# A change to a kernel

A Trainium2 kernel in raw Bass. Each change is traced through the code before it is run; then its result is given, and at the end why.

## The inputs

From the reference program:

~~~python
D_MODEL = 1024
BATCH = 1
SEQ = 512
DEPTH = 1
D_MIX = D_MODEL
MLSTM_WIDTH = D_MIX // 2
N_MLSTM_HEADS = 4
HEAD_DIM = MLSTM_WIDTH // N_MLSTM_HEADS
POOL_WIDTH = D_MIX - MLSTM_WIDTH
POOL_WINDOWS = (2, 4, 8, 16)
N_POOL_GROUPS = len(POOL_WINDOWS)
POOL_GROUP_DIM = POOL_WIDTH // N_POOL_GROUPS
CONV_WIDTH = 4
CHUNK = 64
D_FF = 2816
EPS = 1e-6
OFF_QK = 0
OFF_V = 2 * MLSTM_WIDTH
OFF_O = 3 * MLSTM_WIDTH
OFF_G = 4 * MLSTM_WIDTH
OFF_P = OFF_G + 2 * N_MLSTM_HEADS
D_IN_PROJ = OFF_P + POOL_WIDTH
kernel_name = "hymba_mlstm_pool_macaron"
_drawn_inputs = setup_inputs
def setup_inputs(seed: int = 0) -> dict:
    key = jax.random.key(seed)
    ks = jax.random.split(key, 24)
    nrm = lambda k, shape, scale: jax.random.normal(k, shape, jnp.float32) * scale
    gain = lambda k, shape: 1.0 + 0.1 * jax.random.normal(k, shape, jnp.float32)
    col_scale = jnp.ones((D_IN_PROJ,), jnp.float32).at[OFF_G:OFF_P].set(0.1)
    w_in = nrm(ks[5], (DEPTH, D_MODEL, D_IN_PROJ), D_MODEL ** -0.5) * col_scale
    b_i = nrm(ks[6], (DEPTH, N_MLSTM_HEADS), 0.1)
    b_f = jnp.linspace(3.0, 6.0, N_MLSTM_HEADS, dtype=jnp.float32)[None, :] + nrm(ks[7], (DEPTH, N_MLSTM_HEADS), 0.1)
    return {
        "x": nrm(ks[0], (BATCH, SEQ, D_MODEL), 1.0),
        "ffn1_norm": gain(ks[1], (DEPTH, D_MODEL)),
        "ffn1_w_gate": nrm(ks[2], (DEPTH, D_MODEL, D_FF), D_MODEL ** -0.5),
        "ffn1_w_up": nrm(ks[3], (DEPTH, D_MODEL, D_FF), D_MODEL ** -0.5),
        "ffn1_w_down": nrm(ks[4], (DEPTH, D_FF, D_MODEL), D_FF ** -0.5),
        "mix_norm": gain(ks[8], (DEPTH, D_MODEL)),
        "w_in": w_in,
        "b_gates": jnp.concatenate([b_i, b_f], axis=-1),
        "conv_w": nrm(ks[9], (DEPTH, CONV_WIDTH, 2 * MLSTM_WIDTH), CONV_WIDTH ** -0.5),
        "conv_b": nrm(ks[10], (DEPTH, 2 * MLSTM_WIDTH), 0.01),
        "mh_norm": gain(ks[11], (DEPTH, MLSTM_WIDTH)),
        "pool_w": nrm(ks[12], (DEPTH, N_POOL_GROUPS, POOL_GROUP_DIM, POOL_GROUP_DIM), POOL_GROUP_DIM ** -0.5),
        "pool_scale": gain(ks[13], (DEPTH, POOL_WIDTH)),
        "w_out": nrm(ks[14], (DEPTH, D_MIX, D_MODEL), D_MIX ** -0.5),
        "ffn2_norm": gain(ks[15], (DEPTH, D_MODEL)),
        "ffn2_w_gate": nrm(ks[16], (DEPTH, D_MODEL, D_FF), D_MODEL ** -0.5),
        "ffn2_w_up": nrm(ks[17], (DEPTH, D_MODEL, D_FF), D_MODEL ** -0.5),
        "ffn2_w_down": nrm(ks[18], (DEPTH, D_FF, D_MODEL), D_FF ** -0.5),
        "final_norm": gain(ks[19], (D_MODEL,)),
    }
def setup_inputs(seed=0):
    import zlib
    import numpy as np
    out = dict(_drawn_inputs(seed))
    spreads = {}
    factors = {'conv_b': 24.57}
    for name, (base, spread) in spreads.items():
        noise = np.random.default_rng([zlib.crc32(name.encode()), seed]).standard_normal(out[name].shape)
        drawn = base * np.exp(spread * noise) if base else spread * noise
        out[name] = __import__('jax').numpy.asarray(drawn.astype(out[name].dtype))
    for name, factor in factors.items():
        out[name] = (out[name] * factor).astype(out[name].dtype)
    return out
~~~

## The kernel

This version passes the check below. Parts that the changes do not touch are left out, as marked.

~~~python
from contextlib import ExitStack
import numpy as np
import concourse.bass as bass
from concourse import mybir
F32 = mybir.dt.float32
F32R = mybir.dt.float32r
I32 = mybir.dt.int32
ALU = mybir.AluOpType
ACT = mybir.ActivationFunctionType
P = 128
T = 512
D = 1024
# ... lines 13 to 16 left out
TB = T // P
# ... lines 18 to 39 left out
WO_UNIT = PL_UNIT + HEADS
UPP2 = WO_UNIT + KD
DN2 = UPP2 + 2 * PLAIN[1]
# ... lines 43 to 75 left out
def build_layer(nc, weights, pool_w, x_t, vecs, consts, neg_rows, root_rows, norm_rows, out):
    ctx = ExitStack()
    with ctx:
# ... lines 79 to 97 left out
        mask = sb("mask", [P, P])
        rcol = sb("rcol", [P, TB])
        ycol = sb("ycol", [P, TB])
        tcol = sb("tcol", [P, TB])
        bcol = sb("bcol", [P, TB])
        acol = sb("acol", [P, TB])
        dcol = sb("dcol", [P, TB])
        cols = sb("cols", [P, 2 * TB * HEADS])
        emcol = sb("emcol", [P, TB * HEADS])
        em2 = sb("em2", [P, TB * HEADS])
# ... lines 108 to 110 left out
            xe_lo = ffn_only.enter_context(nc.sbuf_tensor("xe_lo", [P, 3, KH, HALF], F32R))
# ... lines 112 to 117 left out
        turned = sb("turned", [P, P])
        ps = ctx.enter_context(nc.psum_tensor("ps", [P, 8, T], F32))
        ccol, mcol = cols[:, 0:TB * HEADS], cols[:, TB * HEADS:]
# ... lines 121 to 161 left out
        ms_made, rep_made, rinv_made = sem("ms_made"), sem("rep_made"), sem("rinv_made")
# ... lines 163 to 188 left out
        norm_turned, norm_out, norm_in = sem("norm_turned"), sem("norm_out"), sem("norm_in")
# ... lines 190 to 209 left out
            h = PLACE[i] + (par if i == 4 else 0)
            s = (AFTER[p] + h // 2) % SLOTS
            at = slice((h % 2) * T, (h % 2 + 1) * T)
            return w_hi[:, s, at], w_lo[:, s, at]
        def block_of(p, j):
            return raw[:, (AFTER[p] + j // 2) % RAWS, (j % 2) * T:(j % 2 + 1) * T]
        def first_w(tensor, k):
            return tensor[:, 0:SLOTS, k * P:(k + 1) * P]
        def first_high(k):
            if k == 0:
                return zero_hi, 1
            return (first_hi, k) if k < KD - SLOTS else (hi_made, k - KD + SLOTS + 1)
        def loads_of(n):
            return n // RAWS - 1
        @block.sync
        def _(sp):
            def load(n, k):
                sp.dma_start(raw[:, k % RAWS], weights[bass.ds(n, 1)].rearrange("a p n -> p (a n)")
                             ).then_inc(raw_in[k % RAWS], 16)
            for k in range(KD):
                if k == 0:
                    sp.dma_start(x[:, k], x_t[k * P:(k + 1) * P]).then_inc(x_in[k], 16)
                sp.dma_start(first4[:, k], weights[k // 2, :, (k % 2) * T:(k % 2 + 1) * T]).then_inc(first_in[k], 16)
                if k > 0:
                    sp.dma_start(x[:, k], x_t[k * P:(k + 1) * P]).then_inc(x_in[k], 16)
            load(SLOTS, SLOTS)
            load(SLOTS + 1, SLOTS + 1)
            def load_block(p, s, j):
                n = SUP[p] + 2 * s + j // 2
                at = slice((j % 2) * T, (j % 2 + 1) * T)
                sp.dma_start(block_of(p, j), weights[bass.ds(n, 1), :, at].rearrange("a p n -> p (a n)")
                             ).then_inc(blk_in[j], 16)
            def strassen_blocks(p):
                q = AFTER[p]
                sp.wait_ge(lo_made, q - 1)
                load_block(p, 0, 0)
                load_block(p, 0, 1)
# ... lines 247 to 252 stand in the diff
                    sp.wait_ge(f_lo[1], s + SB[p])
                    load_block(p, s, 0)
                    sp.wait_ge(f_lo[4], s + SB[p])
                    load_block(p, s, 3)
                    sp.wait_ge(f_lo[2], s + SB[p])
                    load_block(p, s, 1)
                sp.wait_ge(f_lo[1], SB[p] + NSP[p])
                sp.wait_ge(f_lo[2], SB[p] + NSP[p])
                load(q, q)
                sp.wait_ge(s_made[3], SB[p] + NSP[p])
                sp.wait_ge(f_lo[4], SB[p] + NSP[p])
                load(q + 1, q + 1)
            def units(first, end):
                loops = (end - first) // RAWS
                with sp.Fori(0, loops) as it:
                    for j in range(RAWS):
                        sp.wait_ge(lo_made, it * RAWS + (first + j - RAWS + 1))
                        load(it * RAWS + (first + j), first + j)
                for n in range(first + loops * RAWS, end):
                    sp.wait_ge(lo_made, n - RAWS + 1)
                    load(n, n)
            def spread_norm(i):
                sp.wait_ge(norm_turned, i + 1)
                sp.dma_start(norm_rows[i].rearrange("(b p) -> b p", p=P), turned[0:TB]).then_inc(norm_out, 16)
                sp.wait_ge(norm_out, 16 * (i + 1))
                sp.dma_start(rinv[:], norm_rows[i:i + 1].partition_broadcast(P)).then_inc(norm_in, 16)
            units(SLOTS + RAWS, DN1)
            strassen_blocks(0)
            def spread_row(h):
                sp.dma_start(r_all[h % 2], neg_rows[h:h + 1].partition_broadcast(P)).then_inc(r_in[h % 2], 16)
            def unit(n):
                sp.wait_ge(lo_made, n - RAWS + 1)
                load(n, n)
            units(DN1 + RAWS, MIX + 6)
            spread_norm(0)
            units(MIX + 6, MIX + 15)
            sp.wait_ge(neg_made, 1)
            sp.dma_start(neg_rows, neg_m).then_inc(neg_out, 16)
            sp.wait_ge(neg_out, 16)
            spread_row(0)
            unit(MIX + 15)
            unit(MIX + 16)
            sp.wait_ge(qk_made, 2 * HEADS)
            spread_row(1)
            sp.wait_ge(e_made, 1)
            spread_row(2)
            unit(MIX + 17)
            unit(MIX + 18)
            sp.wait_ge(e_made, 2)
            spread_row(3)
            def spread_root(h):
                sp.wait_ge(turn_made, h + 1)
                sp.dma_start(root_rows[h].rearrange("(b p) -> b p", p=P), turned[0:TB]).then_inc(root_out, 16)
                sp.wait_ge(root_out, 16 * (h + 1))
                if h >= 2:
                    sp.wait_ge(hm_made, h - 1)
                sp.dma_start(root[:, h % 2], root_rows[h:h + 1].partition_broadcast(P)).then_inc(root_in[h % 2], 16)
            spread_root(0)
            unit(MIX + 19)
            spread_root(1)
            unit(MIX + 20)
            spread_root(2)
            unit(MIX + 21)
            unit(MIX + 22)
            spread_root(3)
# ... lines 318 to 331 left out
        def _(pe):
# ... lines 333 to 360 left out
                        pe.matmul(ps[:, n], weight(n, k)[1], plain_x(k, 0), start=False, stop=False)
                    pe.wait_ge(xg_made, k + 1)
                    for n in range(SLOTS):
                        mm = pe.matmul(ps[:, n], weight(n, k)[0], plain_x(k, 1), start=False, stop=False)
                        if k == KH - 1 and n == 0:
                            mm.then_inc(half_used, 1)
                pe.wait_ge(const_in, 16 * 3)
                for k in range(KD - 1, KD):
                    pe.wait_ge(xg_made, k + 1)
                    pe.wait_ge(lo_made, k - KD + SLOTS + 1)
                    mean_columns(0)
                    for n in range(SLOTS):
                        mm = three_passes(ps[:, n], *weight(n, k), plain_x(k, 0), plain_x(k, 1), False, True)
                        mm.then_inc(unit_used, 1)
            def spread_columns(dst, blocks):
                for tb in blocks:
                    mm = pe.matmul(dst[:, tb * P:(tb + 1) * P], ycol[:, tb:tb + 1].broadcast_to([P, P]), ident[:],
                                   start=True, stop=True)
                return mm
            def mean_columns(stage):
                pe.wait_ge(ssq_made, KD * (stage + 1))
                for tb in range(TB):
                    mm = pe.matmul(ps_rep[:, tb:tb + 1], ssq[:, tb * P:(tb + 1) * P],
                                   scalar_of(V_MEAN_D), start=True, stop=True)
                mm.then_inc(ms_made, 1)
            def replicate(stage):
                pe.wait_ge(col_step, STEPS * (stage + 1))
                spread_columns(ps_rep, range(TB)).then_inc(rep_made, 1)
            def turn_norm(stage):
                pe.wait_ge(col_step, STEPS * (stage + 1))
                pe.transpose(ps[0:TB, 7, 0:P], ycol[:], ident[:]).then_inc(rep_made, 1)
            def ffn_up(base, p, stage, mean_at, rep_at):
                def plain(f):
                    def before(unit):
                        def hook(k):
                            if unit == 0:
                                pe.wait_ge(xg_made, KD * stage + k + 1)
# ... lines 398 to 404 stand in the diff
                            first_units()
                        return
                    for i in range(2):
                        n = base + 2 * f + i
                        if f == 3 and i == 1:
                            pe.wait_ge(prod_made, p * FB + 1)
                        column_block(n, n, ps[:, PLAIN_BANKS[f][i]], before(2 * f + i), plain=True, halves=n == SLOTS)
                def moving(i, k):
                    if i in T_OF:
                        return xe_hi[:, T_OF[i], k], xe_lo[:, T_OF[i], k]
                    k = k + KH if i in (2, 3) else k
                    at = slice(HALF, T) if i in (3, 5) else slice(0, HALF)
                    return xg_hi[:, k, at], xg_lo[:, k, at]
                def product(i, s, par, acc, first=False):
                    pe.wait_ge(f_lo[i], s + (SB[p] + 1))
                    hi, lo = factor(i, par, p)
                    for k in range(KH):
                        at = slice(k * P, (k + 1) * P)
                        m_hi, m_lo = moving(i, k)
                        pe.matmul(acc, hi[:, at], m_hi, start=first and k == 0, stop=False, skip_group_check=True)
                        pe.matmul(acc, hi[:, at], m_lo, start=False, stop=False, skip_group_check=True)
                        mm = pe.matmul(acc, lo[:, at], m_hi, start=False, stop=k == KH - 1, skip_group_check=True)
                    mm.then_inc(p_done[i], 1)
                def last_two(s, par, steps):
                    if 3 in steps:
                        pe.wait_ge(p5_copied, s + (SB[p] + 1))
                        product(3, s, par, ps_c[par])
                    if 4 in steps:
                        pe.wait_ge(c22_made, s + (SB[p] + 1))
                        product(4, s, par, ps_b[par])
                def period(s, par, early=False, head=False):
                    if head:
                        pe.wait_ge(b11_made, 2 * (p + 1))
                        pe.wait_ge(te_made, 2 * KH * (p + 1))
                    if not early or PLAIN[p] == 4:
                        pe.wait_ge(prod_made, s + (p * FB + PLAIN[p] - 1))
                    product(1, s, par, ps_b[par], True)
                    if head and PLAIN[p] == 4:
                        pe.wait_ge(gate_scaled, p * FB + PLAIN[p])
                    if not early:
                        pe.wait_ge(c12_made, s + (SB[p] - 1))
                    product(5, s, par, ps_c[par], True)
                    if not head:
                        last_two(s - 1, 1 - par, (3,))
                    pe.wait_ge(p1_copied, s + (SB[p] + 1))
                    product(6, s, par, ps_b[par])
# ... lines 451 to 457 stand in the diff
                    pe.wait_ge(u2_copied, s + (SB[p] + 1))
                    product(7, s, par, ps_b[par])
                for f in range(PLAIN[p]):
                    plain(f)
                period(0, 0, early=True, head=True)
                period(1, 1, early=True)
                with pe.Fori(1, NSP[p] // 2) as it:
                    period(it * 2, 0)
                    period(it * 2 + 1, 1)
                last_two(NSP[p] - 1, 1, (3, 4))
            def down_block(base, p, out_stage, d, j):
                acc = ps[:, 2 + j % 2]
                pe.wait_ge(ssq_made, d + (KD * (out_stage + 1) - 1))
                for f in range(FB):
                    n = base + DN_UNITS * j + f // KD
                    if f == 0:
                        pe.wait_ge(act_made, p * FB + FB - 2)
                    if f == FB - 2:
                        pe.wait_ge(act_made, p * FB + FB)
                    if f % KD == 0:
                        pe.wait_ge(lo_made, d * DN_UNITS + (base + f // KD + 1))
                    mm = three_passes(acc, *weight(n, f % KD), act_hi[:, f], act_lo[:, f],
                                      f == 0, f == FB - 1)
                    if f % KD == KD - 1 or f == FB - 1:
                        mm.then_inc(unit_used, 1)
            def ffn_down(base, p, out_stage, loops):
                with pe.Fori(0, loops) as it:
                    for j in range(4):
                        down_block(base, p, out_stage, it * 4 + j, j)
            def last_blocks():
                def idle_matmuls():
                    for _ in range(IDLE):
                        pe.matmul(ps[:, 0, 0:P], ident[:], ident[:], start=True, stop=True)
                def mean_of_half(a):
                    blocks = range(2 * a, 2 * a + 2)
                    if a == 0:
                        pe.wait_ge(ssq_made, 4 * KD - 1)
# ... lines 495 to 529 left out
            def mixer():
                def scores(h):
# ... lines 532 to 537 left out
                    for S in range(TB):
# ... lines 539 to 545 left out
                def values(h):
                    pe.wait_ge(p_split, h + 1)
                    if h == 0:
                        pe.wait_ge(v_made, TB)
# ... lines 550 to 552 left out
                    for S in range(TB):
# ... lines 554 to 556 left out
                        three_passes(ps_num[:, S * P:T], act_hi[:, VB + S, v], act_lo[:, VB + S, v],
                                          p_hi[:, at], p_lo[:, at], S == 0, S == TB - 1)
                    pe.wait_ge(ks_made, h + 1)
                    for S in range(TB):
# ... lines 561 to 563 left out
                def head_mean(h):
                    pe.wait_ge(sqn_made, h + 1)
                    pe.wait_ge(qsq_made, h + 1)
                    for tb in range(TB):
                        mm = pe.matmul(ps_col[:, SUMW * TB + tb:SUMW * TB + tb + 1], sqn[:, tb * P:(tb + 1) * P],
                                       scalar_of(V_MEAN_H), start=True, stop=True)
                    mm.then_inc(ms_h, 1)
                def head_turn(h):
# ... lines 572 to 574 left out
                    pe.transpose(ps[0:TB, 7, 0:P], ycol[:], ident[:]).then_inc(h_turned, 1)
# ... lines 576 to 612 left out
                def mean_hook(k):
                    if k == 2:
                        mean_columns(1)
                    if k == KD - 1:
                        turn_norm(1)
                for n in range(MIX + 1, O_UNIT):
# ... lines 619 to 626 left out
                    for kk in range(2):
# ... lines 628 to 630 left out
                        for tb in range(TB):
# ... lines 632 to 635 left out
                    if i == 2:
                        pe.wait_ge(cm_made, 1)
                        pe.wait_ge(u_made, 6)
                        for what in range(2):
                            rows = arena[0:HEADS, 1 if what == 0 else 3]
                            for tb in range(TB):
# ... lines 642 to 652 left out
                        head_turn(h - 1)
                proj(4, HEADS - 1)
                proj(5, rep_of=HEADS - 1)
                proj(6)
                proj(7)
                def part(d, ks, first=False, last=False):
                    for k in ks:
                        if k >= HEADS:
                            pe.wait_ge(pmx_made, 2 * HEADS - k)
                        mm = three_passes(ps[:, 4 + d], *weight(WO_UNIT + d, k), act_hi[:, QK + k], act_lo[:, QK + k],
                                          first and k == ks[0], last and k == ks[-1])
                    if last:
                        mm.then_inc(unit_used, 1)
                pe.wait_ge(mix_made, HEADS)
                for d in range(3):
                    pe.wait_ge(lo_made, WO_UNIT + d + 1)
                    part(d, (0, 1, 2, 3), first=True)
                    if d == 0:
                        pool_mix(1)
                pool_mix(2)
                part(0, (7, 6))
                pool_mix(3)
                for ks in ((7, 6), (5,), (4,)):
                    for d in range(3):
                        if d > 0 or ks != (7, 6):
                            part(d, ks, last=ks == (4,))
                for d in range(3, KD):
                    n = WO_UNIT + d
                    if d >= 4:
                        pe.wait_ge(x_new, KD + d - 3)
                    column_block(n, n, ps[:, 4 + d % 4],
                                 m_hi=act_hi[:, QK:QK + KD], m_lo=act_lo[:, QK:QK + KD])
            pe.wait_ge(zeros_made, 1)
            for _ in range(WARMUPS):
                pe.matmul(ps_rep[:, 0:HALF], zeros[:, 0:P], zeros[:, 0:HALF], start=True, stop=True)
            pe.matmul(ps_rep[:, 0:P], zeros[:, 0:P], zeros[:, 0:P], start=True, stop=True)
            pe.wait_ge(vec_in, 16)
# ... lines 690 to 696 stand in the diff
        def _(act):
            act.dma_start(vec[:], vecs).then_inc(vec_in, 16)
            act.preload_act_table_set("silu_and_others")
            def split_hi(k, seen, loads, first=False):
                act.wait_ge(raw_in[k % RAWS], loads * 16)
                if not first:
                    act.wait_ge(unit_used, seen - (SLOTS - 1))
                if k == MIX:
                    act.activation(gate_columns(w_hi[:, k % SLOTS], 0), gate_columns(raw[:, k % RAWS], 0), ACT.Copy
                                   ).then_inc(hi_made, 1)
                else:
                    act.activation(w_hi[:, k % SLOTS], raw[:, k % RAWS], ACT.Copy).then_inc(hi_made, 1)
            def prep_x(d, stage):
                if stage == 0:
                    act.wait_ge(x_in[d], 16)
                else:
                    act.wait_ge(x_new, KD * (stage - 1) + d + 1)
                if stage < 3:
                    hi = xg_hi[:, d] if stage == 1 else plain_x(d, 0)
                    act.activation(hi, x[:, d], ACT.Copy, scale=scalar_of(V_GAIN + stage * KD + d)
                                   ).then_inc(xhi_made, 1)
            def square_x(d, stage):
                n = KD * stage + d
                if n >= 2:
                    act.wait_ge(ssq_made, n - 1)
                act.activation(sq[n % 2], x[:, d], ACT.Square).then_inc(sq_made, 1)
            def terms_first(p, k):
                if k > 0:
                    act.wait_ge(t_step, 4 * (p * KH + k))
                act.activation(b1_sb, x[:, k], ACT.Copy, scale=scalar_of(V_GAIN + 2 * p * KD + k)).then_inc(b1_made, 1)
            def terms_hi(p, k):
                act.wait_ge(t_step, 4 * (p * KH + k) + 1)
                act.activation(xg_hi[:, k, HALF:T], tt[:, 0:HALF], ACT.Copy).then_inc(t_hi_made, 1)
                act.wait_ge(t_step, 4 * (p * KH + k) + 4)
                act.activation(xe_hi[:, :, k], tt[:, HALF:].rearrange("p (a n) -> p a n", n=HALF), ACT.Copy
                               ).then_inc(t_hi_made, 1)
            def own_block(p):
                act.wait_ge(xg_made, KD * 2 * p + KH)
                act.activation(xg_hi[:, 0:KH, 0:HALF], f32(act_hi[:, XP:FB, 0:HALF]), ACT.Copy).then_inc(b11_made, 1)
                act.activation(xg_lo[:, 0:KH, 0:HALF], f32(act_lo[:, XP:FB, 0:HALF]), ACT.Copy).then_inc(b11_made, 1)
            def ffn_up(base, p, stage):
                q = AFTER[p]
                def hi_of(i, s, par):
                    if i in (5, 6, 3, 7):
                        j = {5: 1, 6: 2, 7: 3, 3: 4}[i]
                        act.wait_ge(s_made[j], s + (SB[p] + 1))
                        src = s_sum[j]
                    else:
                        j = {1: 0, 2: 1, 4: 3}[i]
                        act.wait_ge(blk_in[j], s * 16 + 16 * (SB[p] + 1))
                        src = block_of(p, j)
                    act.activation(factor(i, par, p)[0], src, ACT.Copy).then_inc(f_hi[i], 1)
                def silu(f):
                    act.wait_ge(gate_scaled, f + (p * FB + 1))
                    act.activation(g_full, g_full, ACT.Silu).then_inc(silu_made, 1)
                def act_high(f):
                    act.wait_ge(prod_made, f + (p * FB + 1))
                    hi = act_hi[:, bass.ds(f, 1)].rearrange("p a n -> p (a n)")
                    act.activation(hi, u_full, ACT.Copy).then_inc(act_hi_made, 1)
                def split_after(j):
# ... lines 757 to 762 left out
                    act.activation(w_hi[:, n % SLOTS], raw[:, n % RAWS], ACT.Copy).then_inc(hi_made, 1)
                def iteration(s, par, head=False, tail=False):
                    act.wait_ge(p_done[1], s + (SB[p] + 1))
                    act.activation(p1_sb[par], ps_b[par], ACT.Copy).then_inc(p1_copied, 1)
                    if head and p == 0:
                        act_high(PLAIN[p] - 1)
                    if not tail:
                        hi_of(1, s + 1, 1 - par)
                    act.wait_ge(p_done[5], s + (SB[p] + 1))
                    act.activation(p5_sb[par], ps_c[par], ACT.Copy).then_inc(p5_copied, 1)
                    if tail:
                        split_after(0)
                    else:
                        hi_of(5, s + 1, 1 - par)
                    if head:
                        act.wait_ge(unit_used, q)
                        hi_of(4, s + 1, 1 - par)
                    else:
                        act.wait_ge(p_done[3], s + SB[p])
                    hi_of(3, s, par)
                    act.wait_ge(p_done[6], s + (SB[p] + 1))
                    act.activation(u2_sb[par], ps_b[par], ACT.Copy).then_inc(u2_copied, 1)
                    if not tail:
                        hi_of(6, s + 1, 1 - par)
                    if not head:
                        silu(s + (PLAIN[p] - 1))
                    if not head and not tail:
                        act.wait_ge(p_done[4], s + SB[p])
                        hi_of(4, s + 1, 1 - par)
                    if not head:
                        act_high(s + (PLAIN[p] - 1))
                    if tail:
                        split_after(1)
                    else:
                        act.wait_ge(p_done[2], s + (SB[p] + 1))
                        hi_of(2, s + 1, 1 - par)
                        act.wait_ge(p_done[7], s + (SB[p] + 1))
                        hi_of(7, s + 1, 1 - par)
                if p == 0:
                    terms_first(0, 0)
                    act.wait_ge(raw_in[0], 16)
                    act.wait_ge(half_used, 1)
                    act.activation(w_hi[:, 0, 0:T], raw[:, 0, 0:T], ACT.Copy).then_inc(early_hi, 1)
                    terms_hi(0, 0)
                    terms_first(0, 1)
                    own_block(0)
                    terms_hi(0, 1)
                    terms_first(0, 2)
                    act.wait_ge(unit_used, 1)
                    act.activation(w_hi[:, 0, T:], raw[:, 0, T:], ACT.Copy).then_inc(hi_made, 1)
                    split_hi(5, 5, loads_of(5))
                    silu(0)
                    split_hi(6, 6, loads_of(6))
                    act_high(0)
                    silu(1)
                    terms_hi(0, 2)
                    terms_first(0, 3)
                    split_hi(7, 7, loads_of(7))
                    act_high(1)
                    terms_hi(0, 3)
                    silu(2)
                    act.wait_ge(unit_used, q - 3)
                    hi_of(1, 0, 0)
                    hi_of(5, 0, 0)
                    act_high(2)
                else:
# ... lines 829 to 841 stand in the diff
                    hi_of(7, 0, 0)
                    silu(PLAIN[p] - 1)
                else:
                    silu(PLAIN[p] - 1)
                    hi_of(7, 0, 0)
                    hi_of(4, 0, 0)
                    act_high(PLAIN[p] - 1)
                iteration(0, 0, head=True)
                iteration(1, 1)
                with act.Fori(1, NSP[p] // 2 - 1) as it:
                    iteration(it * 2, 0)
                    iteration(it * 2 + 1, 1)
                iteration(NSP[p] - 2, 0)
                iteration(NSP[p] - 1, 1, tail=True)
                silu(FB - 1)
                split_after(2)
                act_high(FB - 1)
                split_after(3)
            def out_blocks(base, per, stage):
                for d in range(KD):
                    for i in range(per):
                        n = base + per * d + SLOTS + i
                        if n < N_UNITS:
                            split_hi(n, n, loads_of(n))
                    if stage == 3 and d == KD - 1:
                        last_gains()
                        continue
                    prep_x(d, stage)
                    square_x(d, stage)
                    if stage == 2 and d >= KH:
                        if d == KH:
                            own_block(1)
                        else:
                            terms_hi(1, d - KH - 1)
                        terms_first(1, d - KH)
                    if stage == 3:
                        act.wait_ge(sq_made, KD * stage + d - FIRST_SQ + 1)
                        act.activation(x[:, d], x[:, d], ACT.Copy, scale=scalar_of(V_GAIN + 3 * KD + d)
                                       ).then_inc(gained, 1)
            def last_gains():
                for a in range(2):
                    at = slice(a * HALF, (a + 1) * HALF)
                    act.wait_ge(last_sq, a + 1)
                    if a == 1:
                        act.wait_ge(ms_made, 5)
                        act.activation(acol[:, 2:4], ps_rep[:, 2:4], ACT.Sqrt, bias=vec[:, V_EPS:V_EPS + 1]
                                       ).then_inc(root_made, 1)
                    act.activation(x[:, KD - 1, at], x[:, KD - 1, at], ACT.Copy,
                                   scale=scalar_of(V_GAIN + 4 * KD - 1)).then_inc(gained, 1)
                    if a == 0:
                        act.preload_act_table_set("sqrt_and_others")
            def turn_norm_out(i):
                act.wait_ge(rep_made, i + 2)
                if i >= 1:
                    act.wait_ge(root_out, 16 * HEADS)
                act.activation(turned[0:TB], ps[0:TB, 7, 0:P], ACT.Copy).then_inc(norm_turned, 1)
            def mixer():
                nxt = [MIX + SLOTS]
                def split_next():
                    split_hi(nxt[0], nxt[0], loads_of(nxt[0]))
                    nxt[0] += 1
                split_next()
                act.preload_act_table_set("natural_log_exp_and_others")
                turn_norm_out(0)
                fr = slice(32, 32 + HEADS)
                act.wait_ge(g_dve, 1)
                act.activation(arena[fr, 1], arena[fr, 0], ACT.Abs, bias=vec[fr, V_BG:V_BG + 1]).then_inc(g_act, 1)
                act.wait_ge(g_act, 1)
                act.activation(arena[fr, 1], arena[fr, 1], ACT.Exp, scale=-1.0).then_inc(g_act, 1)
                act.wait_ge(g_act, 2)
                act.activation(arena[fr, 1], arena[fr, 1], ACT.Ln, bias=ones[fr, 0:1]).then_inc(g_act, 1)
                def finish_qk(i):
                    h, is_k = i // 2, i % 2
                    act.wait_ge(conv_done, i + 1)
                    act.activation(work[:, 2 + i % 2], work[:, 2 + i % 2], ACT.Silu).then_inc(qk_silu, 1)
                    act.wait_ge(qk_silu, i + 1)
                    act.activation(act_hi[:, QK + h + HEADS * is_k], work[:, 2 + i % 2], ACT.Copy,
                                   scale=K_SCALE if is_k else 1.0).then_inc(qk_hi_made, 1)
                pending = None
                for n in range(MIX + 1, V_UNIT[2]):
                    if n in QK_UNIT:
                        i = QK_UNIT.index(n)
                        act.wait_ge(u_made, i + 1)
                        if i >= 2:
                            act.wait_ge(qk_made, i - 1)
                        b = i // 2 + HEADS * (i % 2)
                        act.activation(work[:, 2 + i % 2], work[:, i % 2], ACT.Identity,
                                       bias=scalar_of(V_CONVB + b), scale=scalar_of(V_CONVW + 4 * b + 3)
                                       ).then_inc(conv0, 1)
                    else:
                        finish_qk(pending)
                        pending = None
                    split_next()
                    if pending is not None:
                        finish_qk(pending)
                    pending = i if n in QK_UNIT else None
# ... lines 938 to 944 left out
                def weights_of(h):
# ... lines 946 to 951 left out
                    for S in range(TB - 1):
# ... lines 953 to 956 left out
                    for S in range(TB):
# ... lines 958 to 960 left out
                def probs_hi(h):
# ... lines 962 to 964 left out
                    act.activation(p_hi, probs, ACT.Copy).then_inc(p_hi_made, 1)
# ... lines 966 to 970 left out
                def square_sum(h):
# ... lines 972 to 974 left out
                    act.activation(dcol[:], ps_col[:, 0:SUMW * TB:SUMW], ACT.Square, scale=ROOT_EPS
                                   ).then_inc(qsq_made, 1)
                def turn_out(h):
# ... lines 978 to 980 left out
                    else:
                        act.wait_ge(norm_out, 16)
                    act.activation(turned[0:TB], ps[0:TB, 7, 0:P], ACT.Copy).then_inc(turn_made, 1)
                def mixed_hi(h):
                    act.wait_ge(hm_made, h + 1)
                    act.wait_ge(half_made, 1)
                    act.activation(act_hi[:, QK + h], t1[h % 2], ACT.Copy, scale=half_mh[:, h:h + 1]
                                   ).then_inc(mix_hi_made, 1)
                def pool_hi(i):
# ... lines 990 to 992 left out
                    act.activation(act_hi[:, PO + i % 2], pool_sums[i % 2][(HEADS - i) % 2], ACT.Copy).then_inc(pool_hi_made, 1)
                def pool_mixed_hi(i):
                    g = HEADS - 1 - i
                    act.wait_ge(pm_made, i + 1)
                    act.activation(act_hi[:, QK + HEADS + g], ps[:, 2 + i % 2], ACT.Copy,
                                   scale=scalar_of(V_PSC + g)).then_inc(pmx_hi, 1)
                weights_of(0)
                for tb in range(TB):
                    act.wait_ge(unit_used, V_UNIT[3] + 1)
                    act.activation(act_hi[:, VB + tb], ps[:, v_bank[tb]], ACT.Copy, scale=rcol[:, tb:tb + 1]
# ... lines 1003 to 1008 left out
                act.activation(act_hi[:, PW], arena[:, 4], ACT.Copy).then_inc(pw_hi_made, 1)
# ... lines 1010 to 1044 left out
            for k in range(KD):
                if k == 0:
                    act.wait_ge(vec_in, 16)
                else:
                    act.wait_ge(first_in[k], 16)
                    act.activation(first_w(w_hi, k), first4[:, k].rearrange("p (a n) -> p a n", n=P), ACT.Copy
# ... lines 1051 to 1056 left out
            ffn_up(UPP1, 0, 0)
# ... lines 1058 to 1060 left out
            ffn_up(UPP2, 1, 2)
            out_blocks(DN2, DN_UNITS, 3)
        @block.gpsimd
        def _(pool):
            pool.wait_ge(x_in[3], 16)
            for i, t in enumerate((ident, ones, mask)):
# ... lines 1067 to 1070 left out
            def masked_rows(h):
# ... lines 1072 to 1076 left out
                for S in range(TB):
                    at = slice(S * P, (S + 1) * P)
                    ins = pool.tensor_tensor(r_diag[:, at], r_all[h % 2][:, at], mask[:], ALU.add)
                ins.then_inc(r_diag_made, 1)
            def key_sums(h):
# ... lines 1082 to 1087 left out
                for S in (2, 3):
                    pool.wait_ge(ks_step, (TB - 2) * h + S - 1)
# ... lines 1090 to 1116 left out
        def _(dve):
# ... lines 1118 to 1141 left out
            def rsqrt(step, count, c=slice(0, TB)):
# ... lines 1143 to 1157 left out
            def inverse_rms(stage, c=slice(0, TB)):
# ... lines 1159 to 1166 left out
            def norm_spread(i):
                dve.wait_ge(norm_in, 16 * (i + 1))
            def take_rinv(stage):
                dve.wait_ge(rep_made, stage + 1)
                dve.tensor_copy(rinv[:], ps_rep).then_inc(rinv_made, 1)
                dve.wait_ge(rinv_made, 1 + stage // 2)
# ... lines 1173 to 1195 left out
            def ffn_up(base, p, stage):
# ... lines 1197 to 1217 left out
                def lo_of(i, s, par):
                    src = {1: block_of(p, 0), 2: block_of(p, 1), 4: block_of(p, 3),
                           5: s_sum[1], 6: s_sum[2], 7: s_sum[3], 3: s_sum[4]}[i]
                    hi, lo = factor(i, par, p)
                    dve.wait_ge(f_hi[i], s + (SB[p] + 1))
                    dve.tensor_tensor(lo, src, f32(hi), ALU.subtract).then_inc(f_lo[i], 1)
# ... lines 1224 to 1228 left out
                def plain_gate(f):
                    if f > 0:
                        dve.wait_ge(prod_made, p * FB + f)
                    dve.wait_ge(unit_used, base + 2 * f + 1)
                    dve.tensor_tensor(g_full, ps[:, PLAIN_BANKS[f][0]], rinv[:], ALU.mult).then_inc(gate_scaled, 1)
                def plain_product(f):
                    dve.wait_ge(silu_made, f + (p * FB + 1))
                    dve.wait_ge(unit_used, base + 2 * f + 2)
                    if f > 0:
                        dve.wait_ge(act_made, p * FB + f)
                    dve.tensor_tensor(u_full, ps[:, PLAIN_BANKS[f][1]], g_full, ALU.mult).then_inc(prod_made, 1)
# ... lines 1240 to 1262 left out
                def iteration(s, par, head=False, tail=False):
                    if not tail:
# ... lines 1265 to 1269 left out
                        lo_of(1, s + 1, 1 - par)
                        lo_of(5, s + 1, 1 - par)
                    if head:
                        lo_of(4, s + 1, 1 - par)
# ... lines 1274 to 1277 left out
                    lo_of(3, s, par)
                    if not tail:
                        lo_of(6, s + 1, 1 - par)
# ... lines 1281 to 1283 left out
                    if not head and not tail:
                        lo_of(4, s + 1, 1 - par)
                    corner_11(s, par)
                    if not head:
                        act_low(s + (PLAIN[p] - 1))
                    if not tail:
                        lo_of(2, s + 1, 1 - par)
                    corner_22(s, par)
                    if tail:
                        split_lo(q + 1, q + 1)
                    else:
                        lo_of(7, s + 1, 1 - par)
                if p == 0:
                    terms(0, 0)
                    dve.wait_ge(early_hi, 1)
                    dve.tensor_tensor(w_lo[:, 0, 0:T], raw[:, 0, 0:T], f32(w_hi[:, 0, 0:T]), ALU.subtract).then_inc(early_lo, 1)
                    terms_lo(0, 0)
                    terms(0, 1)
                    inverse_rms(stage)
                    dve.wait_ge(hi_made, SLOTS + 1)
                    dve.tensor_tensor(w_lo[:, 0, T:], raw[:, 0, T:], f32(w_hi[:, 0, T:]), ALU.subtract).then_inc(lo_made, 1)
                    terms_lo(0, 1)
                    take_rinv(stage)
                    plain_gate(0)
                    split_lo(5, 5)
                    plain_product(0)
                    plain_gate(1)
                    split_lo(6, 6)
                    terms(0, 2)
                    act_low(0)
                    plain_product(1)
                    terms_lo(0, 2)
                    split_lo(7, 7)
                    terms(0, 3)
                    act_low(1)
                    plain_gate(2)
                    terms_lo(0, 3)
                    plain_product(2)
                else:
                    inverse_rms(stage)
                    terms_lo(1, 3)
# ... lines 1325 to 1344 stand in the diff
                plain_gate(PLAIN[p] - 1)
                lo_of(7, 0, 0)
                if p == 1:
                    lo_of(4, 0, 0)
                plain_product(PLAIN[p] - 1)
                if p == 1:
                    act_low(PLAIN[p] - 1)
                iteration(0, 0, head=True)
                iteration(1, 1)
                with dve.Fori(1, NSP[p] // 2 - 1) as it:
                    iteration(it * 2, 0)
                    iteration(it * 2 + 1, 1)
                iteration(NSP[p] - 2, 0)
                iteration(NSP[p] - 1, 1, tail=True)
                gate(NSP[p] - 1, 1)
                split_lo(q + 2, q + 2)
                product(NSP[p] - 1, 1)
                act_low(FB - 1)
                split_lo(q + 3, q + 3)
                clear_squares(stage + 1)
            def out_blocks(base, per, stage, acc_of, scaled):
                for d in range(KD if stage < 3 else KD - 1):
                    n = base + per * d
                    for i in range(per - 1):
                        if n + SLOTS + i < N_UNITS:
                            split_lo(n + SLOTS + i, n + SLOTS + i)
                    dve.wait_ge(unit_used, n + per)
                    if scaled:
                        dve.tensor_tensor(work[:, d % 2], acc_of(d), rinv[:], ALU.mult).then_inc(y_scaled, 1)
                        dve.wait_ge(y_scaled, KD * (stage == 3) + d + 1)
                        dve.scalar_tensor_tensor(x[:, d], work[:, d % 2], 0.5, x[:, d],
                                                 ALU.mult, ALU.add).then_inc(x_new, 1)
                    else:
                        dve.tensor_tensor(x[:, d], acc_of(d), x[:, d], ALU.add).then_inc(x_new, 1)
                    last_x_first = stage < 3 and d == KD - 1
                    if last_x_first:
                        dve.wait_ge(x_new, KD * (stage - 1) + d + 1)
                        split_xg(d, stage)
# ... lines 1383 to 1392 left out
            def mixer():
# ... lines 1394 to 1402 left out
                def gates_in():
# ... lines 1404 to 1408 left out
                    norm_spread(0)
# ... lines 1410 to 1465 left out
                dve.tensor_copy(cols[:], ps[:, 3, 0:2 * TB * HEADS]).then_inc(cols_made, 1)
# ... lines 1467 to 1495 left out
                def head_mean_in(h):
                    dve.wait_ge(ms_h, h + 1)
                    dve.wait_ge(hcol_step, HSTEPS * h + 1)
                    dve.scalar_tensor_tensor(acol[:], ps_col[:, SUMW * TB:SUMW * TB + TB], TINY, dcol[:],
# ... lines 1500 to 1541 left out
                for tb in range(TB):
# ... lines 1543 to 1650 left out
            ffn_up(UPP1, 0, 0)
# ... lines 1652 to 1654 left out
            ffn_up(UPP2, 1, 2)
# ... lines 1656 to 1664 left out
def kernel(**inputs):
# ... lines 1666 to 1721 left out
    norm_rows = nc.dram_tensor("norm_rows", (2, T), F32, kind="Internal").ap()
    build_layer(nc, *args, neg_rows, root_rows, norm_rows, out)
    r = run_bass_kernel_spmd(nc, [arrays], core_ids=[0])
    return np.ascontiguousarray(r.results[0]["out"].transpose(0, 3, 2, 1)).reshape(1, T, D)
~~~

## The check

Each version is built for the chip and then run in the instruction-level simulator with its race detector on. The run must end, and the outputs must be finite and agree with the reference within bounds. A version can fail by a data race, a semaphore race, a deadlock, NaN or inf, wrong values, a read of memory that it has not written, or a refusal by the build. The simulator fills memory that was never written with NaN and refuses most reads of bytes that still belong to an earlier tile.

## Change 1, to the kernel above

~~~diff
--- before.py
+++ after.py
@@ -247,6 +247,8 @@
                 sp.wait_ge(lo_made, q)
                 load_block(p, 0, 2)
                 load_block(p, 0, 3)
+                if p == 1:
+                    spread_norm(1)
                 with sp.Fori(1, NSP[p]) as s:
                     sp.wait_ge(s_made[3], s + SB[p])
                     load_block(p, s, 2)
@@ -398,7 +400,7 @@
                             if (unit, k) == mean_at:
                                 mean_columns(stage)
                             if (unit, k) == rep_at:
-                                replicate(stage)
+                                replicate(stage) if p == 0 else turn_norm(stage)
                         return hook
                     if f <= 1 and base == 0:
                         if f == 0:
@@ -451,7 +453,7 @@
                     if not head:
                         last_two(s - 1, 1 - par, (4,))
                     if head:
-                        pe.wait_ge(rinv_made, 1 + p)
+                        pe.wait_ge(rinv_made if p == 0 else norm_turned, 1 + p)
                     else:
                         pe.wait_ge(c11_made, s + SB[p])
                     product(2, s, par, ps_a, True)
@@ -690,7 +692,7 @@
             ffn_up(UPP1, 0, 0, None, (4, 1))
             ffn_down(DN1, 0, 0, KD // 4)
             mixer()
-            ffn_up(UPP2, 1, 2, (1, 2), (2, 0))
+            ffn_up(UPP2, 1, 2, (1, 2), (1, 7))
             ffn_down(DN2, 1, 2, KD // 4 - 1)
             last_blocks()
         @block.scalar
@@ -829,13 +831,14 @@
                     terms_hi(1, 3)
                     act.wait_ge(unit_used, q - 3)
                     hi_of(1, 0, 0)
+                    turn_norm_out(1)
                     hi_of(5, 0, 0)
-                    silu(0)
                 act.wait_ge(unit_used, q - 2)
                 hi_of(6, 0, 0)
+                hi_of(2, 0, 0)
                 if p == 1:
+                    silu(0)
                     act_high(0)
-                hi_of(2, 0, 0)
                 act.wait_ge(unit_used, q - 1)
                 if p == 0:
                     hi_of(4, 0, 0)
@@ -1325,20 +1328,18 @@
                 sum_1(0)
                 sum_3(0, True)
                 sum_2(0)
-                if p == 1:
-                    take_rinv(stage)
-                    plain_gate(0)
                 lo_of(1, 0, 0)
                 lo_of(5, 0, 0)
-                if p == 1:
-                    plain_product(0)
-                else:
+                if p == 0:
                     act_low(2)
                 lo_of(6, 0, 0)
                 sum_4(0, True)
                 if p == 1:
+                    norm_spread(1)
+                    plain_gate(0)
+                    lo_of(2, 0, 0)
+                    plain_product(0)
                     act_low(0)
-                    lo_of(2, 0, 0)
                 else:
                     lo_of(2, 0, 0)
                     lo_of(4, 0, 0)
~~~

### Trace

1. Hunks in order.
- SP: `spread_norm(1)` is added in `strassen_blocks(1)` after `load_block(p, 0, 3)`. It touches `turned`, `norm_rows[1]`, `rinv`, `norm_turned`, `norm_out` and `norm_in`.
- PE hook: for p = 1, `replicate(2)` (into `ps_rep`) becomes `turn_norm(2)` (into `ps[0:TB, 7, 0:P]`).
- PE head: for p = 1 the wait before product 2 into `ps_a` becomes `norm_turned >= 2`.
- PE call: `rep_at` moves from (2, 0) to (1, 7).
- ACT, p = 1: `turn_norm_out(1)` goes between `hi_of(1)` and `hi_of(5)`. `silu(0)` moves behind `hi_of(6)` and `hi_of(2)`.
- DVE, p = 1: `take_rinv` is removed. `norm_spread(1)`, `plain_gate(0)`, `lo_of(2)`, `plain_product(0)`, `act_low(0)` now follow `sum_4(0, True)`.

2. Size of `PLAIN[1]`. On ACT and DVE the p = 1 path handles only f = 0 and f = `PLAIN[p] - 1`, so `PLAIN[1]` is 2. That gives four plain units, UPP2 to UPP2+3, with q = UPP2+4 = DN2. For p = 0, f = 0, 1, 2 and `PLAIN[p] - 1` give 4, which matches q = 8 with splits 5, 6 and 7. The new `rep_at` (1, 7) is the last k of unit 1, after `mean_at` (1, 2).

3. `rep_made` counts. Stage 0 `replicate` gives 1, `turn_norm(1)` gives 2 and `turn_norm(2)` gives 3. `act.wait_ge(rep_made, i + 2)` with i = 1 asks for 3. The total is the same as before, so a later user of `rep_made` sees no shift.

4. `norm_turned`, `norm_out`, `norm_in`. Row 0 leaves them at 1, 16 and 16. The second `turned` copy brings `norm_turned` to 2, SP waits for 2, and the store brings `norm_out` to 32. SP waits `16 * (i + 1)` = 32 before the broadcast, whose completion brings `norm_in` to 32, and DVE waits for 32. Could two DMAs in flight mix on one semaphore? Each second DMA is issued only after the first has reached its full count. The Trainium skill's DMA page says that only the full count means all data landed, and these waits ask for exactly that. The `turn_out` wait `norm_out, 16` is met by the first store alone, because the second comes after `root_out` reaches 64.

5. Overwrite of `turned`. Its last readers are the four root stores. `if i >= 1: act.wait_ge(root_out, 16 * HEADS)` asks for 64, which the fourth store completes, so the read is over. Only `turned[0:TB]` is written and only those rows are read. The DRAM row exists: `norm_rows` has shape (2, T).

6. `rinv` overwritten by DMA. The old mixer values are read by DVE code. The broadcast follows `norm_turned` 2, then `rep_made` 3, then `col_step` 3·STEPS, which DVE produces in `inverse_rms(2)` after the mixer's work. The mixer's full list of `rinv` readers is left out. New readers come after `norm_spread(1)`: `plain_gate(0)` is the first. The removed `take_rinv` also held DVE on `rep_made`; its protection of `ycol` now comes through `norm_in`, which is downstream of `rep_made` 3.

7. Bank 7. `mean_columns(2)` waits `ssq_made` 24, and that needs `x_new` of d = 7, whose accumulator `ps[:, 4 + d % 4]` is bank 7. So DVE has drained it. The transpose waits for all `col_step` values, after DVE used the means. ACT reads `ps[0:TB, 7, 0:P]` and increments `norm_turned` on completion; PE waits for 2 before product 2. Can `ps_a` be bank 7? Its definition is left out, but the wait placed just there in the original indicates it shares the replicated norm's bank. The new wait releases the bank after the new reader, and `pe.transpose` to PSUM with an ACT reader is the form already used for stage 1.

8. Plain banks are now drained later. In the old order `plain_gate(0)` preceded `lo_of(1)`, and `plain_product(0)` preceded `lo_of(6)`. Now both follow `lo_of(6)`. Does a product overwrite a plain bank early? With PLAIN = 2 and `early=True`, period 0 skips the `prod_made` wait, so product 1 into `ps_b[0]` starts on `f_lo[1]`, and product 5 into `ps_c[0]` on `f_lo[5]`. The layout must be inferred. In p = 0 the first four units go to `ps[:, n]`, banks 0 to 3, so `PLAIN_BANKS[0]` and `[1]` are those four. `f == 3 and i == 1` waits for the first product, so f = 3 reuses a bank of f = 0, and f = 2 with the gate of f = 3 takes 4, 5 and 6.

9. Which banks hold `ps_b[0]` and `ps_c[0]`? In the passing code product 1 could run before `plain_product(0)` and `plain_gate(1)`, so `ps_b[0]` is not in the banks of u0, g1 or u1; likewise `ps_c[0]`. Bank g0 alone was protected by the order now removed. For p = 0 the `gate_scaled` 4 wait sits just before product 5, which fits `ps_c[0]` = gate of f = 3 (bank 6). `ps_b[0]` waits `prod_made` 3 there, which fits 4 or 5. If u3 reuses bank 0, `ps_b[0]` cannot be bank 0 either, since prod 3 would not free it. The definitions are left out, but the visible waits point away from g0. Product 6 uses `ps_b[0]` again, so it adds no bank.

10. Second period. `ps_b[1]` and `ps_c[1]` start on the second `lo_of(1)` and `lo_of(5)`, issued in DVE `iteration(0)` after `plain_product(1)`. Those banks stay protected. Product 2 on `f_lo[2]` may now precede `plain_product(0)`, but it writes `ps_a`, not bank u0.

11. Deadlock walk.
- SP: `lo_made` q comes from the splits finished around the output blocks; blocks 0 to 3 load; SP then waits for `norm_turned` 2.
- ACT: `unit_used` q-3 needs unit UPP2 only; `hi_of(1)` has its block; `turn_norm_out(1)` needs PE at unit 1, k = 7.
- PE: that hook needs `col_step`, from DVE's first call `inverse_rms(2)`, which needs `ms_made` from (1, 2).
- DVE: sums 1, 3, 2 and `lo_of(1)` proceed; `lo_of(5)` waits for ACT `hi_of(5)`, which follows the turn; `lo_of(6)` needs `unit_used` q-2, units 0 and 1.

No edge points back.

12. Rest of the head. DVE `norm_spread(1)` and `plain_gate(0)`, with ACT `hi_of(2)` already issued, let `silu(0)` run; `lo_of(2)` needs `f_hi[2]`, which ACT does before `silu(0)`. Then `plain_product(0)`, `act_high(0)`, `act_low(0)` alternate. `hi_of(2)` still stands behind `unit_used` q-2, the protection p = 0 gives the same slot.

13. `rinv_made` now ends at 1. Of the visible waits, PE uses it only for p = 0, and `take_rinv` waits for 1 at stage 0. A use in the left-out last stage cannot be read.

14. Weighing. Counts, `turned`, `norm_rows`, `rinv` and bank 7 all close on printed lines or their order. The riskiest new access is the later read of bank g0 by `plain_gate(0)`, against product 1; the p = 0 waits `prod_made` 3 and `gate_scaled` 4 place those accumulators elsewhere. The forecast is that the version passes.

Verdict before the run: it passes the check (chance of passing: 85 in 100).

### Result

The version read memory that it had not written, or went out of bounds.

~~~text
RuntimeError: Attempt to read data for sbuf tensor xe_lo (id: 32) accessed memory that's potentially conflicting with
  - turned (line 80, 
~~~

## Trying a fix

The message refuses a read of `xe_lo` because its bytes may belong to `turned`; it is cut after line 80. `xe_lo` is entered through `ffn_only` and `turned` is allocated below it, so `turned` likely reuses that space after `ffn_only` closes. On ACT, p = 1 runs `terms_hi(1, 3)` and only then the added `turn_norm_out(1)`, whose copy into `turned[0:TB]` takes bytes of the second FFN's Strassen terms. Step 5 checked only the readers of `turned`. The store in `spread_norm(1)` has the same slip. Row 1 needs [TB, P] floats outside the overlay. `mask` has that shape, stands above the `xe_lo` allocation, and its printed compute reader is the mixer's `masked_rows`. Reusing it costs no SBUF, whereas allocating `turned` earlier could add 512 bytes per partition to the peak.

~~~diff
--- before.py
+++ after.py
@@ -276,5 +276,5 @@
             def spread_norm(i):
                 sp.wait_ge(norm_turned, i + 1)
-                sp.dma_start(norm_rows[i].rearrange("(b p) -> b p", p=P), turned[0:TB]).then_inc(norm_out, 16)
+                sp.dma_start(norm_rows[i].rearrange("(b p) -> b p", p=P), (turned if i == 0 else mask)[0:TB]).then_inc(norm_out, 16)
                 sp.wait_ge(norm_out, 16 * (i + 1))
                 sp.dma_start(rinv[:], norm_rows[i:i + 1].partition_broadcast(P)).then_inc(norm_in, 16)
@@ -898,5 +898,5 @@
                 if i >= 1:
                     act.wait_ge(root_out, 16 * HEADS)
-                act.activation(turned[0:TB], ps[0:TB, 7, 0:P], ACT.Copy).then_inc(norm_turned, 1)
+                act.activation((turned if i == 0 else mask)[0:TB], ps[0:TB, 7, 0:P], ACT.Copy).then_inc(norm_turned, 1)
             def mixer():
                 nxt = [MIX + SLOTS]
~~~

Row 1 no longer touches `turned`, so the terms in `xe_lo` survive until the products read them. No semaphore count and no space total changes. The new risk is `mask`: its last read must be ordered before ACT's write, likely through `r_diag_made` and the mixer's later chain, and no left-out line may need it afterwards. The order of the plain banks in change 1 could still hide a second fault, but a pass is likelier. Chance of passing: 80 in 100.

The patched version passed the check.

The run confirms that row 1 in `mask` removes the refused access, and that the check finds no race over `mask`; the patched version was not run on a chip. The two hunks ran together. This cures the fault and keeps change 1 whole, but gives up the contents of `mask[0:TB]` after the mixer. `mask` is [P, P], not [TB, P]; row 1 takes its first `TB` rows. The lines that order its last read before the new write are left out, so that order rests on the run alone. The wait for `root_out` stays, though row 1 no longer writes `turned`. Allocating `turned` above `ffn_only` is untested.

## Why change 1 failed

The deciding rule is the check's ownership rule: most reads of one tensor are refused while bytes that they cover still belong to another. It is stated under the check.

In the printed lines before the change, `turned` was used only in the mixer, and the low terms were written again before the second FFN read them (the body of `terms_lo` is left out).

A chip would be harmed as well: the copy physically replaces live terms on four partitions, and wrong values can follow (not run).

The trace in hindsight. Step 5 failed. It says "Only `turned[0:TB]` is written and only those rows are read", and closes on the four root stores. It assumed that readers under the name `turned` were the only readers of those bytes. Step 1 listed the buffer by name, and no step asked which allocation its address shares.

The printed code showed the danger: the name `ffn_only` suggests space that is lent out between the FFNs (the lines that open and close it are left out), `turned = sb(...)` stands one level out, and `moving` returns `xe_lo` in every `ffn_up`. Moving a mixer buffer's use into `ffn_up` ends that separation.

Step 14 is therefore false where it says that `turned` closes, and its riskiest access, bank g0, was the wrong place. The semaphore counts in steps 3 and 4 (3, 2, 32, 32) recount correctly. Step 9's placement of `ps_b[0]` and `ps_c[0]` was inferred from waits, and the patched version passes with that order unchanged.

To carry over. When a change uses an existing scratch buffer in another phase, find the context in which it is allocated and which phase-only tensors (here those on `ffn_only`) gave up space before it. Then check that, on the shared bytes, none of them is live at the new write and none is written before the last read of the new value.
